# A change to a kernel

A Trainium2 kernel in raw Bass. Each change is traced through the code before it is run; then its result is given, and at the end why.

## The inputs

From the reference program:

~~~python
D_MODEL = 1024
BATCH = 1
SEQ = 1024
DEPTH = 2
DEC_BATCH = 1
DEC_SEQ = 32
PAST_LEN = 256
CHUNK = 64
Q_BLOCK = 128
N_A = (DEPTH + 1) // 2
N_B = DEPTH - N_A
PLE_DIM = 256
EPS = 1e-6
NEG = -1e30
H_A = 16
Q_RANK = 512
KV_RANK = 256
QK_NOPE = 64
QK_ROPE = 32
V_DIM = 64
ROPE_THETA = 10000.0
MLA_SCALE = (QK_NOPE + QK_ROPE) ** -0.5
H_B = 16
KV_H_B = 4
HD_B = 64
G_B = H_B // KV_H_B
FOX_SCALE = HD_B ** -0.5
FORGET_BIAS = 3.0
D_FF = ((8 * D_MODEL + 3 * 256 - 1) // (3 * 256)) * 256
kernel_name = "yoco_mla_fox_streaming_step"
_drawn_inputs = setup_inputs
def setup_inputs(seed: int = 0) -> dict:
    key = jax.random.key(seed)
    ks = iter(jax.random.split(key, 48))
    def nrm(shape, scale=1.0):
        return scale * jax.random.normal(next(ks), shape, jnp.float32)
    def gain(shape):
        return 1.0 + 0.05 * nrm(shape)
    d = D_MODEL
    return {
        "x_prompt": nrm((BATCH, SEQ, d)),
        "x_sample": nrm((DEC_BATCH, DEC_SEQ, d)),
        "p_prompt": nrm((DEPTH, BATCH, SEQ, PLE_DIM)),
        "p_sample": nrm((DEPTH, DEC_BATCH, DEC_SEQ, PLE_DIM)),
        "cache_ckv": nrm((N_A, DEC_BATCH, PAST_LEN, KV_RANK)),
        "cache_kr": nrm((N_A, DEC_BATCH, PAST_LEN, QK_ROPE)),
        "cache_k": nrm((DEC_BATCH, PAST_LEN, KV_H_B, HD_B)),
        "cache_v": nrm((DEC_BATCH, PAST_LEN, KV_H_B, HD_B)),
        "cache_logf": jax.nn.log_sigmoid(FORGET_BIAS + nrm((DEC_BATCH, PAST_LEN, H_B))),
        "w_dq": nrm((N_A, d, Q_RANK), d ** -0.5),
        "g_q": gain((N_A, Q_RANK)),
        "w_uq": nrm((N_A, Q_RANK, H_A * (QK_NOPE + QK_ROPE)), Q_RANK ** -0.5),
        "w_dkv": nrm((N_A, d, KV_RANK + QK_ROPE), d ** -0.5),
        "g_kv": gain((N_A, KV_RANK)),
        "w_uk": nrm((N_A, KV_RANK, H_A, QK_NOPE), KV_RANK ** -0.5),
        "w_uv": nrm((N_A, KV_RANK, H_A, V_DIM), KV_RANK ** -0.5),
        "w_oa": nrm((N_A, H_A * V_DIM, d), (H_A * V_DIM) ** -0.5),
        "g_shared": gain((d,)),
        "w_kb": nrm((d, KV_H_B * HD_B), d ** -0.5),
        "w_vb": nrm((d, KV_H_B * HD_B), d ** -0.5),
        "w_f": nrm((d, H_B), d ** -0.5),
        "b_f": FORGET_BIAS + 0.5 * nrm((H_B,)),
        "w_qb": nrm((N_B, d, H_B * HD_B), d ** -0.5),
        "w_ob": nrm((N_B, H_B * HD_B, d), (H_B * HD_B) ** -0.5),
        "g_mix_pre": gain((DEPTH, d)),
        "g_mix_post": gain((DEPTH, d)),
        "g_ffn_pre": gain((DEPTH, d)),
        "g_ffn_post": gain((DEPTH, d)),
        "w_gate": nrm((DEPTH, d, D_FF), d ** -0.5),
        "w_up": nrm((DEPTH, d, D_FF), d ** -0.5),
        "w_down": nrm((DEPTH, D_FF, d), D_FF ** -0.5),
        "w_ple": nrm((DEPTH, PLE_DIM, d), PLE_DIM ** -0.5),
        "g_ple_gate": gain((DEPTH, d)),
        "w_ple_gate": nrm((DEPTH, d, d), d ** -0.5),
        "g_ple_post": gain((DEPTH, d)),
    }
def setup_inputs(seed=0):
    import zlib
    import numpy as np
    out = dict(_drawn_inputs(seed))
    spreads = {}
    factors = {'g_ple_gate': 4.271}
    for name, (base, spread) in spreads.items():
        noise = np.random.default_rng([zlib.crc32(name.encode()), seed]).standard_normal(out[name].shape)
        drawn = base * np.exp(spread * noise) if base else spread * noise
        out[name] = __import__('jax').numpy.asarray(drawn.astype(out[name].dtype))
    for name, factor in factors.items():
        out[name] = (out[name] * factor).astype(out[name].dtype)
    return out
~~~

## The kernel

This version passes the check below. Parts that the changes do not touch are left out, as marked.

~~~python
from contextlib import ExitStack
import concourse.bass as bass
from concourse import mybir
F32 = mybir.dt.float32
F32R = mybir.dt.float32r
ACT = mybir.ActivationFunctionType
ALU = mybir.AluOpType
AX = mybir.AxisListType
P = 128
D = 1024
KD = D // P
SEQ, DEC, PAST = 1024, 32, 256
T = SEQ + DEC
TK = T + PAST
NB = 3
TB = T // NB
KB = 4
TKB = TK // KB
KT = (TK + P - 1) // P
H = 16
Q_RANK, KV_RANK, NOPE, ROPE, VD = 512, 256, 64, 32, 64
KVH, HD = 4, 64
PLE = 256
F = 2816
NF = F // P
EPS = 1e-6
NEG = -1e30
FOX_SCALE = HD ** -0.5
UW = 1024
LIN = [("dq", 4, "mix_pre0"), ("dkv", 2, "mix_pre0"), ("kr", 1, "mix_pre0"), ("uk", 2, None),
# ... lines 31 to 34 left out
GAINS = ["mix_pre0", "q", "mix_post0", "ffn_pre0", "ffn_post0", "ple_gate0", "ple_post0", "shared",
         "shared_v", "shared_v2", "mix_pre1", "mix_post1", "ffn_pre1", "ffn_post1", "ple_gate1",
         "ple_post1", "kv", "bf"]
GAIN_AT = {name: 8 * i for i, name in enumerate(GAINS)}
def unit_places():
    first, used, gained = {}, {}, {}
    at, use, gain = 0, [0, 0, 0], [0, 0, 0]
    for name, n, g in LIN:
        first[name], used[name], gained[name] = at, list(use), list(gain)
        at += n
        for u in range(n):
            s = u % 3 if name.startswith("ffn") else u % 2
            use[s] += 1
            if g is not None and s < 2:
                gain[s] += 1
    return first, used, gained, at
UNIT0, USED, GAINED, UNITS = unit_places()
GROUPS = [("dq", 12), ("dkv", 6), ("kr", 3), ("uk", 8 * KB), ("uv", 2 * KT), ("uq", 48), ("oa", 24),
          ("pe0", 24), ("pg0", 24), ("kb", 6), ("wf", 3), ("vb", 9), ("qb", 24), ("ob", 24),
          ("pe1", 24), ("pg1", 24)]
GROUP0 = {}
_at = 0
for _n, _c in GROUPS:
    GROUP0[_n] = _at
    _at += _c
LBANKS = 6
CHAIN = [("post", 0), ("post", 1), ("pre", 0), ("post", 2), ("pre", 1), ("pre", 2)]
NORMS = ([("s0", "pre", b) for b in range(NB)] + [("s1", "q", b) for b in range(NB)]
         + [("s1", "kv", b) for b in range(NB)]
         + [(s, k, b) for s in ("s2", "s3", "s4", "s5", "s6") for k, b in CHAIN]
         + [("s7", "post", b) for b in range(NB)])
NORM_AT = {n: i for i, n in enumerate(NORMS)}
POST_GAIN = {"s2": "mix_post0", "s3": "ffn_post0", "s4": "ple_post0", "s5": "mix_post1",
             "s6": "ffn_post1", "s7": "ple_post1"}
ORDER = [7, 0, 6, 1, 5, 4, 2, 8, 3]
STEPS = len(ORDER)
PAIR = 2 * STEPS
T_LAG = 3
PV_LAG, OUT_LAG = 2, 3
CHUNKS = []
for _s in range(PAIR):
    _i = ORDER[_s % STEPS]
    _n = 3 if _i == 8 else _i + 1
    CHUNKS += [(_s, _i, _k, min(4, _n - _k)) for _k in range(0, _n, 4)]
HC = len(CHUNKS) // 2
OUT_AFTER = {4: 0, 8: 1, 3: 2}
def chunk(c):
    s, i, k0, n = CHUNKS[c % (2 * HC)]
    last = k0 + n == (3 if i == 8 else i + 1)
    return s + c // (2 * HC) * PAIR, i, k0, n, last
def chunks_of(s):
    at = s // PAIR * 2 * HC
    return [at + c for c, x in enumerate(CHUNKS) if x[0] == s % PAIR]
D_AT = [16 + (9 * d) // 2 for d in range(24)]
PER_UNIT = {"dq": 3, "dkv": 3, "kr": 3, "uk": 4 * KB, "uv": KT, "uq": 6, "oa": 3, "pe0": 12, "pg0": 3,
            "kb": 3, "wf": 3, "vb": 9, "qb": 3, "ob": 3, "pe1": 12, "pg1": 3}
def group_after(name, slot, j):
    if name == "vb":
        return GROUP0[name] + 9
    return j * (2 * PER_UNIT[name]) + (GROUP0[name] + PER_UNIT[name] * (slot + 1))
HI_COUNT = [sum(n[1] != "post" for n in NORMS[:k + 1]) for k in range(len(NORMS))]
def build_program(nc, io):
    with ExitStack() as ctx:
        base = (nc.sbuf_base + 31) // 32 * 32
        end = nc.sbuf_usable_end
        def at(name, shape, dt, offset):
            n = 4
            for x in shape[1:]:
                n *= x
            n = (n + 31) // 32 * 32
            assert base + offset + n <= end, (name, base + offset + n - end)
            return nc.alloc_sbuf_tensor_at(name, shape, dt, offset=base + offset), offset + n
        res, o = at("residual", [P, KD, T], F32, 0)
        n_off = o
# ... lines 109 to 118 left out
        NGC = 8 * len(GAINS)
# ... lines 120 to 124 left out
        ident, o = at("ident", [P, P], F32, o)
# ... lines 126 to 133 left out
        assert o <= top
        cc, o = at("cached_latent", [P, 2, PAST], F32, scr + 4 * (2 * KD * TB + 4 * TB))
        krf, o = at("rope_key", [ROPE, T], F32, o)
        assert o <= top
# ... lines 138 to 141 left out
        praw, o = at("ple_raw", [P, 2, T], F32, scr)
        ph, o = at("ple_hi", [P, 2, T], F32R, o)
        pl, o = at("ple_lo", [P, 2, T], F32R, o)
        gt, o = at("gate", [P, 2, TB], F32, o)
        assert o <= top
        yo = scr - 4 * KD * T
        fz, o = at("forget_z", [H, T], F32, yo)
        fe, o = at("forget_e", [H, T], F32, o)
        fu, o = at("forget_u", [H, T], F32, o)
        fl, o = at("forget_l", [H, T], F32, o)
        flog, o = at("forget_log", [H, TK], F32, o)
        fcum, o = at("forget_cum", [H, TK], F32, o)
        qh, o = at("q_hi", [P, 2, T], F32R, attn_off)
        ql, o = at("q_lo", [P, 2, T], F32R, o)
        kh, o = at("k_hi", [P, 2, TK], F32R, o)
        kl, o = at("k_lo", [P, 2, TK], F32R, o)
        vh, o = at("v_hi", [P, 2, KT, VD], F32R, o)
        vl, o = at("v_lo", [P, 2, KT, VD], F32R, o)
        pr, o = at("probs", [P, 3, SEQ], F32, o)
        pth, o = at("probs_t_hi", [P, 2, 4, P], F32R, o)
        ptl, o = at("probs_t_lo", [P, 2, 4, P], F32R, o)
        nmx, o = at("neg_max", [P, 2], F32, o)
        rsum, o = at("row_sum", [P, 2], F32, o)
        rinv, o = at("row_inv", [P, 2], F32, o)
        assert o <= top
        rawoff = attn_off - 3 * UW * 4
        qraw, o = at("q_raw", [P, T], F32, rawoff)
        kraw, o = at("k_raw", [P, TK], F32, o)
        vraw, o = at("v_raw", [P, KT, VD], F32, o)
        assert o == attn_off
        ps = ctx.enter_context(nc.psum_tensor("ps", [P, 8, 512], F32))
        def sem(name):
            return ctx.enter_context(nc.semaphore(name))
        const_in = sem("const_in")
        ones_set = sem("ones_set")
        const_r = sem("const_r")
        x_in = [sem(f"x_in{b}") for b in range(NB)]
        w_raw = [sem(f"w_raw{s}") for s in range(3)]
        w_gain = [sem(f"w_gain{s}") for s in range(2)]
        w_hi = [sem(f"w_hi{s}") for s in range(3)]
        w_rdy = [sem(f"w_rdy{s}") for s in range(3)]
        lin_rd = sem("lin_rd")
# ... lines 184 to 201 left out
        at_kr, at_fix = sem("at_kr"), sem("at_fixed_rows")
        at_s, at_t, at_pv = sem("at_scores"), sem("at_turned"), sem("at_pv")
        at_nm, at_r, at_p, at_lo, at_olo = (sem("at_negmax"), sem("at_rinv"), sem("at_probs"),
                                            sem("at_pt_lo"), sem("at_o_lo"))
        at_e, at_hi, at_ohi = sem("at_exp"), sem("at_pt_hi"), sem("at_o_hi")
        fences = {e: sem(f"fence_{e}") for e in ("pe", "act", "dve", "pool", "sp")}
        def fence(eng, me, n):
            eng.drain().then_inc(fences[me], 1)
            for e, s in fences.items():
                if e != me:
                    eng.wait_ge(s, n)
        def bank(g):
            return g % LBANKS
        kA, vA, qA, qB, nck = io["kA"], io["vA"], io["qA"], io["qB"], io["nck"]
        def turned(c, buf):
            _, i, _, n, _ = chunk(c)
            v = ps[:, 4 + c % 2, :].rearrange("p (t q) -> p t q", q=P)
            if i < 8:
                return [(buf[:, c % 2, 0:n, :], v[:, 0:n, :])]
            return [(buf[:, c % 2, 0:2, 0:DEC], v[:, 0:2, 0:DEC]), (buf[0:DEC, c % 2, 2, 0:DEC], v[0:DEC, 2, 0:DEC])]
        def out_part(c, i, buf):
            _, tile, _, _, last = chunk(c)
            hp = c // HC
            rows = slice(64 * (hp % 2), 64 * (hp % 2) + 64)
            pair = i + (-1 if c < 0 else 0)
            part = OUT_AFTER[tile]
            cols, src = ((slice(512, SEQ), ps[0:VD, 7, :]), (slice(SEQ, T), ps[0:VD, 7, 0:DEC]),
                         (slice(0, 512), ps[0:VD, 6, :]))[part]
            return buf[rows, pair, cols], src, 3 * hp + part + 1
        def is_out(c):
            return chunk(c)[4] and chunk(c)[1] in OUT_AFTER
        block = ctx.enter_context(nc.Block())
        @block.sync
        def _(sp):
            def load_unit(name, slot, use, unit):
                if not (isinstance(use, int) and use == 0):
                    sp.wait_ge(w_rdy[slot], use)
                sp.dma_start(wraw[:, slot, :], io["units"][unit]).then_inc(w_raw[slot], 16)
            def lin_load(name, j):
                load_unit(name, j % 2, USED[name][j % 2] + j // 2, UNIT0[name] + j)
            def lin_load_pair(name, i):
                for s in range(2):
                    load_unit(name, s, i + USED[name][s], i * 2 + (UNIT0[name] + s))
            sp.dma_start(gains[:], io["gains"]).then_inc(const_in, 16)
            sp.dma_start(ident[:], io["ident"]).then_inc(const_in, 16)
            for b in range(NB):
                sp.dma_start(res[:, :, b * TB:(b + 1) * TB], io["xT"][:, :, b * TB:(b + 1) * TB]).then_inc(x_in[b], 16)
                if b == 0:
# ... lines 250 to 255 left out
            lin_load("dq", 3)
            for name in ("dkv", "kr"):
                for j in range(dict((n, c) for n, c, _ in LIN)[name]):
                    lin_load(name, j)
# ... lines 260 to 266 left out
            sp.dma_start(cs[:], io["cs"]).then_inc(tab_in, 16)
            def store(slot, dst, src, waits, count=1):
                for s, v in waits:
                    sp.wait_ge(s, v)
                sp.dma_start(dst, src).then_inc(st_out[slot], 16)
            for m in range(8):
                if m < 2:
# ... lines 274 to 296 left out
            def attn_loads(layer, h, first):
                if not first:
                    sp.wait_ge(at_split, h + layer * H)
                n = 0
                if layer == 0:
                    sp.dma_start(qraw[:], qA[h]).then_inc(at_raw, 16)
                    sp.dma_start(kraw[0:NOPE, :], io["kA_h"][h]).then_inc(at_raw, 16)
                    sp.dma_start(vraw[:, 0:KT - 1, :], io["vA_full"][h]).then_inc(at_raw, 16)
                    sp.dma_start(vraw[0:TK % P, KT - 1, :], io["vA_last"][h]).then_inc(at_raw, 16)
                else:
                    sp.dma_start(qraw[0:HD, :], qB[h]).then_inc(at_raw, 16)
                    sp.dma_start(kraw[HD:HD + 1, :], nck[h]).then_inc(at_raw, 16)
            def attn_loads_kv(kv):
                sp.dma_start(kraw[0:HD, 0:T], io["kT_h"][kv]).then_inc(at_raw, 16)
                sp.dma_start(kraw[0:HD, T:TK], io["ckT"][kv]).then_inc(at_raw, 16)
                sp.dma_start(vraw[:, 0:8, :], io["v_full"][kv]).then_inc(at_raw, 16)
                sp.dma_start(vraw[0:DEC, 8, :], io["v_new"][kv]).then_inc(at_raw, 16)
                sp.dma_start(vraw[DEC:P, 8, :], io["cv0"][kv]).then_inc(at_raw, 16)
                sp.dma_start(vraw[:, 9, :], io["cv1"][kv]).then_inc(at_raw, 16)
                sp.dma_start(vraw[0:DEC, 10, :], io["cv2"][kv]).then_inc(at_raw, 16)
            for r in range(2):
                rows = slice(NOPE + r * ROPE, NOPE + (r + 1) * ROPE)
# ... lines 319 to 386 left out
        def _(pool):
            LAST = {}
            def split(slot, use, gain, gained=None, free=None):
                raw = wraw[:, slot, :]
                pool.wait_ge(w_raw[slot], use * 16 + 16)
                if gain is not None:
                    g = gains[:, GAIN_AT[gain]:GAIN_AT[gain] + 8].unsqueeze(2).to_broadcast((P, 8, P))
                    raw8 = raw.rearrange("p (k m) -> p k m", k=8)
                    pool.tensor_tensor(raw8, raw8, g, ALU.mult).then_inc(w_gain[slot], 1)
                    pool.wait_ge(w_gain[slot], gained + 1)
                if free is not None:
                    pool.wait_ge(*free)
                pool.tensor_tensor(wh[:, slot, :], raw, ones[:, 0:1].to_broadcast((P, UW)), ALU.mult).then_inc(w_hi[slot], 1)
                pool.wait_ge(w_hi[slot], use + 1)
                pool.tensor_tensor(wl[:, slot, :], raw, wh[:, slot, :].bitcast(F32), ALU.subtract).then_inc(w_rdy[slot], 1)
            def lin_split(name, j, gain):
                s = j % 2
                split(s, USED[name][s] + j // 2, gain, GAINED[name][s] + j // 2, LAST.get(s))
                LAST[s] = (lin_rd, group_after(name, s, j // 2))
            def lin_split_loop(name, gain, n=4):
                for s in range(2):
                    split(s, USED[name][s], gain, GAINED[name][s], LAST.get(s))
                with pool.Fori(1, n) as i:
                    for s in range(2):
                        split(s, i + USED[name][s], gain, i + GAINED[name][s],
                              (lin_rd, (i - 1) * (2 * PER_UNIT[name]) + group_after(name, s, 0)))
                for s in range(2):
                    LAST[s] = (lin_rd, group_after(name, s, n - 1))
            def attn_split(layer, parity, h, first):
                pool.wait_ge(at_raw, h * 64 + 64 if layer == 0 else h * 144 + (16 * 4 * H - 144 * H + 144))
                if not first:
                    pool.wait_ge(at_pv, h * HC - HC)
                krows = NOPE if layer == 0 else HD + 1
                qrows = P if layer == 0 else HD
# ... lines 421 to 473 left out
                def tile(f, down_free):
                    split(0, f + (u[0] + 1), gain, f + (g[0] + 1), (fg_rd, f * 3 + (3 * f0 + 3)))
                    split(2, f + u[2], None, None, down_free)
                    split(1, f + (u[1] + 1), gain, f + (g[1] + 1), (fu_rd, f * 3 + (3 * f0 + 3)))
# ... lines 478 to 508 left out
        def _(pe):
            def three(out, ah, al, bh, bl, first, last):
                nc.tensor.matmul(out, ah, bh, start=first, stop=False)
                nc.tensor.matmul(out, ah, bl, start=False, stop=False)
                return nc.tensor.matmul(out, al, bh, start=False, stop=last)
            def wcols(slot, c0, n):
                return wh[:, slot, c0:c0 + n], wl[:, slot, c0:c0 + n]
            def bank_free(g):
                if not isinstance(g, int) or g >= LBANKS:
                    pe.wait_ge(lin_ev, g - (LBANKS - 1))
            def lin_unit(g0, b0, slot, use, xh, xl, K, heads, M, blocks, first_waits=()):
                pe.wait_ge(w_rdy[slot], use + 1)
                n = 0
                for m in range(heads):
                    for b, (c, w) in enumerate(blocks):
                        if m == 0 and first_waits:
                            for s, v in first_waits[b]:
                                pe.wait_ge(s, v)
# ... lines 527 to 533 left out
            TBL = [(b * TB, TB) for b in range(NB)]
            def lin_static(name, xh, xl, K=8, heads=1, M=P, blocks=TBL, waits=()):
                n = {nm: c for nm, c, _ in LIN}[name]
                per = heads * len(blocks)
                for j in range(n):
                    g = GROUP0[name] + j * per
                    lin_unit(g, g, j % 2, USED[name][j % 2] + j // 2, xh, xl, K, heads, M, blocks,
                             waits if j == 0 else ())
            def lin_loop(name, xh, xl, K=8, heads=1, waits=()):
                per = heads * NB
                for b in waits:
                    for s, v in b:
                        pe.wait_ge(s, v)
                with pe.Fori(0, 4) as i:
                    for s in range(2):
                        g = GROUP0[name] + s * per
                        lin_unit(i * (2 * per) + g, g, s, i + USED[name][s], xh, xl, K, heads, P, TBL)
            def norm(key, K):
                k = NORM_AT[key]
                pe.wait_ge(n_sq, k + 1)
                if k:
                    pe.wait_ge(n_rt, k)
                for j in range(K):
                    mm = nc.tensor.matmul(ps[:, 7, 0:TB], ones[:], sq[:, k % 2, j, :], start=(j == 0), stop=(j == K - 1))
                mm.then_inc(n_mm, 1)
            def norm_chain(s):
                for kind, b in CHAIN:
                    norm((s, kind, b), KD)
            def n_ready(s, kind="pre"):
                return [[(n_done, NORM_AT[s, kind, b] + 1)] for b in range(NB)]
# ... lines 564 to 567 left out
            lin_static("dkv", nh, nl)
            lin_static("kr", nh, nl, M=2 * ROPE)
            for kind, K in (("q", 4), ("kv", 2)):
                for b in range(NB):
                    norm(("s1", kind, b), K)
            fence(pe, "pe", 1)
            KBL = [(b * TKB, TKB) for b in range(KB)]
            lin_static("uk", cvh, cvl, K=2, heads=4, blocks=KBL)
            for half in range(2):
                pe.wait_ge(w_rdy[half], USED["uv"][half] + 1)
                for kt in range(KT):
                    g = GROUP0["uv"] + half * KT + kt
                    rows = min(P, TK - kt * P)
                    bank_free(g)
                    for k in range(2):
                        c = slice(kt * P, kt * P + rows)
                        bh, bl = wcols(half, k * 512, 512)
                        mm = three(ps[0:rows, bank(g), :], cvh[:, k, c], cvl[:, k, c], bh, bl, k == 0, k == 1)
                    mm.then_inc(lin_rd, 1)
            lin_loop("uq", nh, nl, K=4, heads=2)
            fence(pe, "pe", 2)
            def attn_pe(layer):
                rows = P if layer == 0 else HD + 1
                base_n = layer * H * STEPS
                def scores(pair_no, s, first):
                    hp, i = s // STEPS, ORDER[s % STEPS]
                    if s % STEPS == 0:
                        pe.wait_ge(at_split, pair_no * 2 + (layer * H + hp + 1))
                    if not (first and s < 2):
                        pe.wait_ge(at_e, pair_no * PAIR + (base_n + s - 1))
                    qc = slice(i * P, i * P + (P if i < 8 else DEC))
                    M = P if i < 8 else DEC
                    k0, k1 = (0, (i + 1) * P) if i < 8 else (SEQ, TK)
                    buf = 2 * (s % 2)
                    masked = i < 8 or layer == 1
                    nb = 0
                    c = k0
                    while c < k1:
                        w = min(512, k1 - c)
                        out = ps[0:M, buf + nb, 0:w]
                        dg = masked and (c + w == k1 if i < 8 else c == k0)
                        mm = three(out, qh[0:rows, hp, qc], ql[0:rows, hp, qc], kh[0:rows, hp, c:c + w],
                                   kl[0:rows, hp, c:c + w], True, not dg)
                        if dg:
                            dc = w - P if i < 8 else 0
                            mm = nc.tensor.matmul(ps[0:M, buf + nb, dc:dc + M], ident_r[0:M, 0:M],
                                                  mask_r[0:M, layer, 0:M], start=False, stop=True)
                        c += w
                        nb += 1
                    mm.then_inc(at_s, 1)
                base_c = layer * H * HC
                def turn_waits(i, c, first):
                    s, _, k0, _, _ = chunk(c)
                    if k0 == 0:
                        pe.wait_ge(at_p, i * PAIR + (base_n + s + 1))
                    if not (first and c < 2):
                        pe.wait_ge(at_lo, i * (2 * HC) + (base_c + c - 1))
                def turn(i, c, first):
                    s, tile, k0, n, _ = chunk(c)
                    M = P if tile < 8 else DEC
                    if tile < 8:
                        turn_waits(i, c, first)
                    for j in range(n):
                        kt = k0 + j
                        kr = P if (tile < 8 or kt < 2) else DEC
                        mm = nc.tensor.transpose(ps[0:kr, 4 + c % 2, j * P:j * P + M],
                                                 pr[0:M, s % 3, kt * P:kt * P + kr], ident[0:M, 0:M])
                    mm.then_inc(at_t, 1)
                def pv(i, c, first):
                    _, tile, k0, n, last = chunk(c)
                    hp = c // HC
                    if k0 == 0:
                        need = {7: 3 * hp - 1, 0: 3 * hp, 8: 3 * hp + 1}.get(tile)
                        if need is not None and not (first and need <= 0):
                            pe.wait_ge(at_olo, i * 6 + (3 * layer * H + need))
                    pe.wait_ge(at_lo, i * (2 * HC) + (base_c + c + 1))
                    M = P if tile < 8 else DEC
                    if tile < 8:
                        out = ps[0:VD, 6 + tile // 4, (tile % 4) * P:(tile % 4 + 1) * P]
                    else:
                        out = ps[0:VD, 7, 0:DEC]
                    for j in range(n):
                        kt = k0 + j
                        kr = P if (tile < 8 or kt < 2) else DEC
                        vt = kt if tile < 8 else 8 + kt
                        mm = three(out, vh[0:kr, hp % 2, vt, :], vl[0:kr, hp % 2, vt, :], pth[0:kr, c % 2, j, 0:M],
                                   ptl[0:kr, c % 2, j, 0:M], kt == 0, last and j == n - 1)
                    mm.then_inc(at_pv, 1)
                def pair(i, first, drain=False):
                    for s in range(T_LAG if drain else PAIR):
                        if not drain:
                            scores(i, s, first)
                        for c in chunks_of(s - T_LAG):
                            if c < 0 and first:
                                continue
                            sample = chunk(c)[1] == 8
# ... lines 664 to 666 left out
                            turn(i, c, first)
                            if (c >= PV_LAG or not first) and not sample:
                                pv(i, c - PV_LAG, first)
                    if drain:
                        for c in range(-PV_LAG, 0):
                            pv(i, c, False)
                pair(0, True)
                with pe.Fori(1, H // 2) as i:
                    pair(i, False)
# ... lines 676 to 682 left out
                def down(f, par, d):
                    m, b = d // NB, d % NB
                    if d == 0:
                        pe.wait_ge(w_rdy[2], f + (u[2] + 1))
                        pe.wait_ge(f_lo, f * 3 + (3 * f0 + 3))
                    if not (isinstance(f, int) and f == 0 and layer == 0 and d < 2):
                        pe.wait_ge(f_acc, f * 24 + (24 * f0 + d - 1))
                    mm = three(ps[:, 6 + d % 2, 0:TB], wh[:, 2, m * P:(m + 1) * P], wl[:, 2, m * P:(m + 1) * P],
                               hh[:, par, b * TB:(b + 1) * TB], hl[:, par, b * TB:(b + 1) * TB], True, True)
                    mm.then_inc(fd_rd, 1)
# ... lines 693 to 720 left out
            def tail_pe(layer):
                s0 = 2 + 3 * layer
                lin_loop(("oa", "ob")[layer], nh, nl)
                norm_chain(f"s{s0}")
                ffn_pe(layer)
                norm_chain(f"s{s0 + 1}")
                pe.wait_ge(p_lo, layer + 1)
                lin_static(f"pe{layer}", ph, pl, K=2, heads=4)
                lin_loop(f"pg{layer}", nh, nl, waits=n_ready(f"s{s0 + 1}"))
# ... lines 730 to 753 left out
        def _(act):
            def take(g, b, out, rows, w, func=ACT.Copy, **kw):
                act.wait_ge(lin_rd, g + 1)
                nc.scalar.activation(out, ps[0:rows, b, 0:w], func, **kw).then_inc(lin_ev, 1)
            SRC = {"q": (0, 4), "kv": (4, 2)}
            def squares(key, waits):
                k = NORM_AT[key]
                s, kind, b = key
# ... lines 762 to 770 left out
                else:
                    k0, K = SRC[kind]
                    src = y[:, k0:k0 + K, c]
                nc.scalar.activation(sq[:, k % 2, 0:K, :], src, ACT.Square).then_inc(n_sq, 1)
            def rest(key, hi_waits=()):
                k = NORM_AT[key]
                s, kind, b = key
# ... lines 778 to 783 left out
                if kind != "post":
# ... lines 785 to 794 left out
                    src = y[:, 6:8, c] if kind == "kv" else sq[:, k % 2, 0:K, :]
                    nc.scalar.activation(out, src, ACT.Copy).then_inc(n_hi, 1)
            def norms(keys, waits, hi_waits=()):
                last = None
                for key in keys:
                    squares(key, waits(key))
                    if last:
                        rest(last, hi_waits)
                    last = key
                rest(last, hi_waits)
            def chain_waits(ready):
                def waits(key):
                    s, kind, b = key
                    if kind == "post":
                        return ready[b]
                    return [(n_done, NORM_AT[s, "post", b] + 1)]
                return waits
# ... lines 812 to 818 left out
            for b in range(NB):
                g = GROUP0["kr"] + b
                take(g, bank(g), y[0:2 * ROPE, 6, b * TB:(b + 1) * TB], 2 * ROPE, TB)
            norms([("s1", "q", b) for b in range(NB)] + [("s1", "kv", b) for b in range(NB)],
                  lambda key: [(lin_ev, GROUP0["kr"] + 3)])
            act.wait_ge(cache_in, 16)
            nc.scalar.activation(cvh[:, :, T:TK], cc[:], ACT.Copy).then_inc(cc_hi, 1)
# ... lines 826 to 830 left out
                    g = GROUP0["uk"] + m * KB + b
                    take(g, bank(g), stg[:, m % 2, b * TKB:(b + 1) * TKB], P, TKB)
            for g in range(2 * KT):
                rows = min(P, TK - (g % KT) * P)
                act.wait_ge(st_out[g % 2], 16 * (4 + g // 2))
                take(GROUP0["uv"] + g, bank(GROUP0["uv"] + g), stg[0:rows, g % 2, 0:512], rows, 512)
            with act.Fori(0, 4) as i:
                for h in range(4):
                    act.wait_ge(st_out[h % 2], i * 32 + 16 * (4 + KT + h // 2))
                    for b in range(NB):
                        g = GROUP0["uq"] + h * NB + b
                        take(i * 12 + g, bank(g), stg[:, h % 2, b * TB:(b + 1) * TB], P, TB)
            fence(act, "act", 2)
            def attn_act(layer):
                base_n, base_c = layer * H * STEPS, layer * H * HC
                def exps(i, s, first):
                    tile = ORDER[s % STEPS]
                    M = P if tile < 8 else DEC
                    n = (tile + 1) * P if tile < 8 else TK - SEQ
                    act.wait_ge(at_nm, i * PAIR + (base_n + s + 1))
                    if not (first and s < 3):
                        act.wait_ge(at_t, i * (2 * HC) + (base_c + chunks_of(s - 3)[-1] + 1))
                    src = ps[0:M, 2 * (s % 2):2 * (s % 2) + 2, :].rearrange("p a b -> p (a b)")[:, 0:n]
                    nc.scalar.activation(pr[0:M, s % 3, 0:n], src, ACT.Exp, bias=nmx[0:M, s % 2:s % 2 + 1],
                                         accum_out=rsum[0:M, s % 2:s % 2 + 1]).then_inc(at_e, 1)
                def hi(i, c, first):
                    act.wait_ge(at_t, i * (2 * HC) + (base_c + c + 1))
                    if not (first and c < 2):
                        act.wait_ge(at_pv, i * (2 * HC) + (base_c + c - 1))
                    for dst, src in turned(c, pth):
                        last = nc.scalar.activation(dst, src, ACT.Copy)
                    last.then_inc(at_hi, 1)
                def outs(i, c):
                    if is_out(c):
                        dst, src, _ = out_part(c, i, nh)
                        act.wait_ge(at_pv, i * (2 * HC) + (base_c + c + 1))
                        nc.scalar.activation(dst, src, ACT.Copy).then_inc(at_ohi, 1)
                def pair(i, first, drain=False):
                    for s in range(T_LAG if drain else PAIR):
                        todo = [] if drain else [s]
                        for c in chunks_of(s - T_LAG):
                            if c >= 0 or not first:
                                hi(i, c, first)
                            if c >= OUT_LAG or not first:
                                outs(i, c - OUT_LAG)
                            while todo:
                                exps(i, todo.pop(), first)
                    if drain:
                        for c in range(-OUT_LAG, 0):
                            outs(i, c)
                pair(0, True)
                with act.Fori(1, H // 2) as i:
                    pair(i, False)
                pair(H // 2, False, True)
            attn_act(0)
            fence(act, "act", 3)
            def ffn_act(layer):
                f0 = layer * NF
                def tile(f, par, first):
                    for b in range(NB):
                        act.wait_ge(fg_rd, f * 3 + (3 * f0 + b + 1))
                        if not (first and layer == 0):
                            act.wait_ge(f_lo, f * 3 + (3 * f0 + b - 2))
                        nc.scalar.activation(sg[:, b, :], ps[:, b, 0:TB], ACT.Silu).then_inc(f_sg, 1)
                    for b in range(NB):
                        act.wait_ge(f_u, f * 3 + (3 * f0 + b + 1))
                        if not first:
                            if not (isinstance(f, int) and f + f0 < 2):
                                act.wait_ge(fd_rd, f * 24 + (24 * f0 - 24))
                        nc.scalar.activation(hh[:, par, b * TB:(b + 1) * TB], sg[:, b, :], ACT.Copy).then_inc(f_hi, 1)
# ... lines 901 to 925 left out
                def gates(i, first):
                    for n in range(2 * NB):
                        g = GROUP0[f"pg{layer}"] + n
                        if not (first and n < 2):
                            act.wait_ge(g_mul, i * 6 + (24 * layer + n - 1))
                        take(i * 6 + g, bank(g), gt[:, n % 2, :], P, TB, ACT.Sigmoid)
# ... lines 932 to 952 left out
            act.wait_ge(fx_a, 1)
            nc.scalar.activation(fe[:], fe[:], ACT.Exp, scale=-1.0).then_inc(fx_a, 1)
            act.wait_ge(fx_v, 1)
            nc.scalar.activation(fl[:], fu[:], ACT.Ln).then_inc(fx_a, 1)
# ... lines 957 to 972 left out
        def _(dve):
            V = nc.vector
            def norm(key):
# ... lines 976 to 979 left out
                K = {"q": 4, "kv": 2}.get(kind, KD)
                raw = sq[:, k % 2, 0:K, :]
                dve.wait_ge(n_rt, k + 1)
                V.reciprocal(rs[:, k % 2, :], rt[:, k % 2, :]).then_inc(n_rs, 1)
                dve.wait_ge(n_rs, k + 1)
                by = rs[:, k % 2, :].unsqueeze(1).to_broadcast((P, K, TB))
                if kind == "kv":
                    V.tensor_tensor(raw, src, by, ALU.mult).then_inc(kv_raw, 1)
                    dve.wait_ge(kv_raw, b + 1)
                    for j in range(K):
# ... lines 990 to 993 left out
                else:
                    V.tensor_tensor(raw, src, by, ALU.mult).then_inc(n_ap, 1)
                if kind == "post":
                    dve.wait_ge(n_ap, k + 1)
# ... lines 998 to 1011 left out
            dve.wait_ge(const_in, 48)
            V.tensor_copy(ident_r[:], ident[:])
            V.tensor_copy(mask_r[:], y[:, 0, 0:2 * P].rearrange("p (a q) -> p a q", a=2)).then_inc(const_r, 1)
            dve.wait_ge(tab_in, 16)
            for b in range(NB):
                c = slice(b * TB, (b + 1) * TB)
                dve.wait_ge(lin_ev, GROUP0["kr"] + b + 1)
                V.tensor_tensor(y[0:ROPE, 6, c], y[0:ROPE, 6, c], krt[0:ROPE, c], ALU.mult)
                V.tensor_tensor(krf[:, c], y[ROPE:2 * ROPE, 6, c], krt[ROPE:2 * ROPE, c], ALU.mult).then_inc(kr_a, 1)
                dve.wait_ge(kr_a, b + 1)
                V.tensor_tensor(krf[:, c], krf[:, c], y[0:ROPE, 6, c], ALU.add).then_inc(kr_done, 1)
            dve.wait_ge(kr_done, NB)
            for kind in ("q", "kv"):
                for b in range(NB):
                    norm(("s1", kind, b))
            dve.wait_ge(cc_hi, 1)
            V.tensor_tensor(cvl[:, :, T:TK], cc[:], cvh[:, :, T:TK].bitcast(F32), ALU.subtract).then_inc(cc_lo, 1)
            fence(dve, "dve", 1)
            dve.wait_ge(tab_in, 32)
            with dve.Fori(0, 4) as i:
                for h in range(4):
                    for b in range(NB):
                        c = slice(b * TB, (b + 1) * TB)
                        dve.wait_ge(lin_ev, i * 12 + (GROUP0["uq"] + h * NB + b + 1))
                        V.tensor_tensor(stg[:, h % 2, c], stg[:, h % 2, c], cs[:, c], ALU.mult).then_inc(q_done, 1)
            fence(dve, "dve", 2)
            def attention(layer):
                base_n, base_c = layer * H * STEPS, layer * H * HC
                def shape(s):
                    tile = ORDER[s % STEPS]
                    return (P, (tile + 1) * P) if tile < 8 else (DEC, TK - SEQ)
                def neg_max(i, s):
                    M, n = shape(s)
                    dve.wait_ge(at_s, i * PAIR + (base_n + s + 1))
                    src = ps[0:M, 2 * (s % 2):2 * (s % 2) + 2, :].rearrange("p a b -> p (a b)")[:, 0:n]
                    V.tensor_reduce(nmx[0:M, s % 2:s % 2 + 1], src, AX.X, ALU.max, negate=True).then_inc(at_nm, 1)
                def normalise(i, s):
                    M, n = shape(s)
                    dve.wait_ge(at_e, i * PAIR + (base_n + s + 1))
                    V.reciprocal(rinv[0:M, s % 2:s % 2 + 1], rsum[0:M, s % 2:s % 2 + 1]).then_inc(at_r, 1)
                    dve.wait_ge(at_r, i * PAIR + (base_n + s + 1))
                    V.tensor_scalar(pr[0:M, s % 3, 0:n], pr[0:M, s % 3, 0:n], rinv[0:M, s % 2:s % 2 + 1],
                                    None, ALU.mult).then_inc(at_p, 1)
                def lo(i, c):
                    dve.wait_ge(at_hi, i * (2 * HC) + (base_c + c + 1))
                    for (dst, src), (hi, _) in zip(turned(c, ptl), turned(c, pth)):
                        last = V.tensor_tensor(dst, src, hi.bitcast(F32), ALU.subtract)
                    last.then_inc(at_lo, 1)
                def outs(i, c):
                    if is_out(c):
                        dst, src, n = out_part(c, i, nl)
                        dve.wait_ge(at_ohi, i * 6 + (3 * layer * H + n))
                        V.tensor_tensor(dst, src, out_part(c, i, nh)[0].bitcast(F32), ALU.subtract).then_inc(at_olo, 1)
                def pair(i, first, drain=False):
                    for s in range(T_LAG if drain else PAIR):
                        if not drain:
                            neg_max(i, s)
                        todo = [s - 1] if (s >= 1 or not first) and not (drain and s > 0) else []
                        while todo:
                            normalise(i, todo.pop())
                        for c in chunks_of(s - T_LAG):
                            if c >= 0 or not first:
                                lo(i, c)
                            if c >= OUT_LAG or not first:
                                outs(i, c - OUT_LAG)
                    if drain:
                        for c in range(-OUT_LAG, 0):
                            outs(i, c)
                pair(0, True)
                with dve.Fori(1, H // 2) as i:
                    pair(i, False)
                pair(H // 2, False, True)
            def ffn(layer):
                f0 = layer * NF
                events = sorted([(p, "down", d) for d, p in enumerate(D_AT)]
                                + [(72 + 24 * (b + 1), "mul", b) for b in range(NB)]
                                + [(108 + 21 * b, "lo", b) for b in range(NB)])
                def down(f, d, first):
                    m, b = d // NB, d % NB
                    c = slice(b * TB, (b + 1) * TB)
                    dve.wait_ge(fd_rd, f * 24 + (24 * f0 + d + 1))
                    if first:
                        V.tensor_copy(y[:, m, c], ps[:, 6 + d % 2, 0:TB]).then_inc(f_acc, 1)
                    else:
                        V.tensor_tensor(y[:, m, c], ps[:, 6 + d % 2, 0:TB], y[:, m, c], ALU.add).then_inc(f_acc, 1)
                def tile(f, par, first, second=False):
                    for _, what, x in events:
# ... lines 1099 to 1102 left out
                        elif what == "mul":
                            dve.wait_ge(f_sg, f * 3 + (3 * f0 + x + 1))
                            dve.wait_ge(fu_rd, f * 3 + (3 * f0 + x + 1))
                            V.tensor_tensor(sg[:, x, :], ps[:, 3 + x, 0:TB], sg[:, x, :], ALU.mult).then_inc(f_u, 1)
                        else:
                            dve.wait_ge(f_hi, f * 3 + (3 * f0 + x + 1))
# ... lines 1109 to 1117 left out
            def tail(layer):
# ... lines 1119 to 1126 left out
                with dve.Fori(0, 4) as i:
                    for n in range(2 * NB):
                        c = slice((n % NB) * TB, (n % NB + 1) * TB)
                        dve.wait_ge(lin_ev, i * 6 + (GROUP0[f"pg{layer}"] + n + 1))
                        V.tensor_tensor(y[:, i * 2 + n // NB, c], gt[:, n % 2, :], y[:, i * 2 + n // NB, c],
                                        ALU.mult).then_inc(g_mul, 1)
            attention(0)
            fence(dve, "dve", 3)
# ... lines 1135 to 1139 left out
            def chained(ins):
                link[0] += 1
                ins.then_inc(fx_v, 1)
                dve.wait_ge(fx_v, link[0])
# ... lines 1144 to 1151 left out
            dve.wait_ge(cache_in, 32)
            def scan(cols, initial):
                n = cols.stop - cols.start
                chained(V.tensor_tensor_scan(fcum[:, cols], ones[0:H, 0:1].to_broadcast((H, n)), flog[:, cols],
                                             initial, ALU.mult, ALU.add))
# ... lines 1157 to 1166 left out
def _weight_units(np, w):
    def cols(m, width=P):
        r, c = m.shape
        return m.reshape(r // P, P, c // width, width).transpose(2, 1, 0, 3).reshape(c // width, P, -1)
    def packed(tiles, n):
        t, p, c = tiles.shape
        return tiles.reshape(t // n, n, p, c).transpose(0, 2, 1, 3).reshape(t // n, p, n * c)
    def padded(m):
        out = np.zeros((m.shape[0], P), m.dtype)
        out[:, :m.shape[1]] = m
        return cols(out)
    def swapped(m):
        return np.concatenate([m[..., ROPE // 2:], m[..., :ROPE // 2]], -1)
    uq = w["w_uq"][0].reshape(Q_RANK, H, NOPE + ROPE)
    uq = np.concatenate([uq, swapped(uq[..., NOPE:])], -1).reshape(Q_RANK, H * P)
    kr = w["w_dkv"][0][:, KV_RANK:]
    def ffn(i):
        g, u = cols(w["w_gate"][i]), cols(w["w_up"][i])
        d = w["w_down"][i].reshape(NF, P, D)
        order = [g[0], u[0]]
        for f in range(NF - 1):
            order += [g[f + 1], d[f], u[f + 1]]
        return np.stack(order + [d[NF - 1]])
    def moving(m, per):
        r, c = m.shape
        return m.reshape(r // P // per, per, P, c).transpose(0, 2, 1, 3).reshape(-1, P, per * c)
# ... lines 1193 to 1208 left out
    def tiles(v):
        return v.reshape(-1, P).T
    def eight(v, places):
        out = np.zeros((P, 8), v.dtype)
        t = tiles(v)
        for j, k in enumerate(places):
            out[:, j] = t[:, k]
        return out
# ... lines 1217 to 1219 left out
    cols = {"mix_pre0": eight(w["g_mix_pre"][0], every), "q": eight(w["g_q"][0], [0, 1, 2, 3] * 2),
            "mix_post0": eight(w["g_mix_post"][0], every), "ffn_pre0": eight(w["g_ffn_pre"][0], every),
            "ffn_post0": eight(w["g_ffn_post"][0], every), "ple_gate0": eight(w["g_ple_gate"][0], every),
            "ple_post0": eight(w["g_ple_post"][0], every), "shared": eight(w["g_shared"], every),
            "shared_v": eight(w["g_shared"], [0, 0, 1, 1, 2, 2, 3, 3]),
            "shared_v2": eight(w["g_shared"], [4, 4, 5, 5, 6, 6, 7, 7]),
# ... lines 1226 to 1244 left out
def kernel(**w):
# ... lines 1246 to 1249 left out
    krt, cs, masks, ident = _position_tables(np)
# ... lines 1251 to 1265 left out
    io = {n: nc.dram_tensor(n, a.shape, F32, kind="ExternalInput").ap() for n, a in arrays.items()}
    def dram(name, shape, kind="Internal"):
        io[name] = nc.dram_tensor(name, shape, F32, kind=kind).ap()
# ... lines 1269 to 1294 left out
    def rows(a):
        a = c(a.T)
        return a[None, :SEQ], a[None, SEQ:]
# ... lines 1298 to 1306 left out
~~~

## The check

Each version is built for the chip and then run in the instruction-level simulator with its race detector on. The run must end, and the outputs must be finite and agree with the reference within bounds. A version can fail by a data race, a semaphore race, a deadlock, NaN or inf, wrong values, a read of memory that it has not written, or a refusal by the build. The simulator fills memory that was never written with NaN and refuses most reads of bytes that still belong to an earlier tile. The race detector takes semaphore waits and drains, with what follows from them, as order. Queue order serves between TensorE's matmuls and transposes, except in the row-tile case below; on another engine it does not order a compute instruction's write after an earlier compute instruction's read, whatever the distance. It also counts as data races, when nothing orders them, two engines on one PSUM bank and 32-partition quadrant, reads included; two matmuls from different row tiles of one tiling mode into one bank and quadrant; and two Pool instructions in which different Q7 cores both read or both write the same 16 partitions, the cores being counted from each operand's start partition. A wait on an engine's compute instruction covers its earlier compute instructions. Most reads of SBUF or PSUM bytes last written under another tensor's name are refused, padding included.

## Change 1, to the kernel above

~~~diff
--- before.py
+++ after.py
@@ -66,7 +66,7 @@
 NORM_AT = {n: i for i, n in enumerate(NORMS)}
 POST_GAIN = {"s2": "mix_post0", "s3": "ffn_post0", "s4": "ple_post0", "s5": "mix_post1",
              "s6": "ffn_post1", "s7": "ple_post1"}
-ORDER = [7, 0, 6, 1, 5, 4, 2, 8, 3]
+ORDER = [7, 6, 0, 5, 1, 4, 8, 2, 3]
 STEPS = len(ORDER)
 PAIR = 2 * STEPS
 T_LAG = 3
@@ -77,7 +77,22 @@
     _n = 3 if _i == 8 else _i + 1
     CHUNKS += [(_s, _i, _k, min(4, _n - _k)) for _k in range(0, _n, 4)]
 HC = len(CHUNKS) // 2
-OUT_AFTER = {4: 0, 8: 1, 3: 2}
+KEYS = [(_i + 1) * P for _i in range(8)] + [DEC + PAST]
+S_BANK = {7: 0, 6: 2, 0: 0, 5: 2, 1: 0, 4: 0, 8: 2, 2: 3, 3: 2}
+PROB_AT = {_i: sum(KEYS[:_i]) for _i in range(9)}
+OUT_PARTS = sorted([(4, 5, 6, 7), (8,), (0, 1, 2, 3)], key=lambda _t: max(ORDER.index(_i) for _i in _t))
+OUT_AFTER = {max(_t, key=ORDER.index): _p for _p, _t in enumerate(OUT_PARTS)}
+PART_OF = {_i: _p for _p, _t in enumerate(OUT_PARTS) for _i in _t}
+def score_banks(s):
+    i = ORDER[s % STEPS]
+    return range(S_BANK[i], S_BANK[i] + (KEYS[i] + 511) // 512)
+def banks_before(s):
+    return next(t for t in range(s - 1, s - STEPS - 1, -1) if set(score_banks(t)) & set(score_banks(s)))
+def part_needed(tile, hp):
+    if tile != min(OUT_PARTS[PART_OF[tile]], key=ORDER.index):
+        return None
+    return (3 * hp + PART_OF[4] + 1 if tile == 8
+            else 3 * (hp - 1) + (PART_OF[8] if tile > 3 else PART_OF[0]) + 1)
 def chunk(c):
     s, i, k0, n = CHUNKS[c % (2 * HC)]
     last = k0 + n == (3 if i == 8 else i + 1)
@@ -157,12 +172,12 @@
         kl, o = at("k_lo", [P, 2, TK], F32R, o)
         vh, o = at("v_hi", [P, 2, KT, VD], F32R, o)
         vl, o = at("v_lo", [P, 2, KT, VD], F32R, o)
-        pr, o = at("probs", [P, 3, SEQ], F32, o)
+        pr, o = at("probs", [P, sum(KEYS)], F32, o)
         pth, o = at("probs_t_hi", [P, 2, 4, P], F32R, o)
         ptl, o = at("probs_t_lo", [P, 2, 4, P], F32R, o)
-        nmx, o = at("neg_max", [P, 2], F32, o)
-        rsum, o = at("row_sum", [P, 2], F32, o)
-        rinv, o = at("row_inv", [P, 2], F32, o)
+        nmx, o = at("neg_max", [P, STEPS], F32, o)
+        rsum, o = at("row_sum", [P, STEPS], F32, o)
+        rinv, o = at("row_inv", [P, STEPS], F32, o)
         assert o <= top
         rawoff = attn_off - 3 * UW * 4
         qraw, o = at("q_raw", [P, T], F32, rawoff)
@@ -225,9 +240,12 @@
             rows = slice(64 * (hp % 2), 64 * (hp % 2) + 64)
             pair = i + (-1 if c < 0 else 0)
             part = OUT_AFTER[tile]
-            cols, src = ((slice(512, SEQ), ps[0:VD, 7, :]), (slice(SEQ, T), ps[0:VD, 7, 0:DEC]),
-                         (slice(0, 512), ps[0:VD, 6, :]))[part]
+            cols, src = ((slice(SEQ, T), ps[0:VD, 7, 0:DEC]) if tile == 8 else
+                         (slice(512, SEQ), ps[0:VD, 7, :]) if tile > 3 else (slice(0, 512), ps[0:VD, 6, :]))
             return buf[rows, pair, cols], src, 3 * hp + part + 1
+        def score_tile(tile):
+            M = P if tile < 8 else DEC
+            return ps[0:M, 0:4, :].rearrange("p a b -> p (a b)")[:, 512 * S_BANK[tile]:512 * S_BANK[tile] + KEYS[tile]]
         def is_out(c):
             return chunk(c)[4] and chunk(c)[1] in OUT_AFTER
         block = ctx.enter_context(nc.Block())
@@ -593,12 +611,12 @@
                     hp, i = s // STEPS, ORDER[s % STEPS]
                     if s % STEPS == 0:
                         pe.wait_ge(at_split, pair_no * 2 + (layer * H + hp + 1))
-                    if not (first and s < 2):
-                        pe.wait_ge(at_e, pair_no * PAIR + (base_n + s - 1))
+                    if not (first and banks_before(s) < 0):
+                        pe.wait_ge(at_e, pair_no * PAIR + (base_n + banks_before(s) + 1))
                     qc = slice(i * P, i * P + (P if i < 8 else DEC))
                     M = P if i < 8 else DEC
                     k0, k1 = (0, (i + 1) * P) if i < 8 else (SEQ, TK)
-                    buf = 2 * (s % 2)
+                    buf = S_BANK[i]
                     masked = i < 8 or layer == 1
                     nb = 0
                     c = k0
@@ -631,13 +649,14 @@
                         kt = k0 + j
                         kr = P if (tile < 8 or kt < 2) else DEC
                         mm = nc.tensor.transpose(ps[0:kr, 4 + c % 2, j * P:j * P + M],
-                                                 pr[0:M, s % 3, kt * P:kt * P + kr], ident[0:M, 0:M])
+                                                 pr[0:M, PROB_AT[tile] + kt * P:PROB_AT[tile] + kt * P + kr],
+                                                 ident[0:M, 0:M])
                     mm.then_inc(at_t, 1)
                 def pv(i, c, first):
                     _, tile, k0, n, last = chunk(c)
                     hp = c // HC
                     if k0 == 0:
-                        need = {7: 3 * hp - 1, 0: 3 * hp, 8: 3 * hp + 1}.get(tile)
+                        need = part_needed(tile, hp)
                         if need is not None and not (first and need <= 0):
                             pe.wait_ge(at_olo, i * 6 + (3 * layer * H + need))
                     pe.wait_ge(at_lo, i * (2 * HC) + (base_c + c + 1))
@@ -846,13 +865,12 @@
                 def exps(i, s, first):
                     tile = ORDER[s % STEPS]
                     M = P if tile < 8 else DEC
-                    n = (tile + 1) * P if tile < 8 else TK - SEQ
+                    k = s % STEPS
                     act.wait_ge(at_nm, i * PAIR + (base_n + s + 1))
-                    if not (first and s < 3):
-                        act.wait_ge(at_t, i * (2 * HC) + (base_c + chunks_of(s - 3)[-1] + 1))
-                    src = ps[0:M, 2 * (s % 2):2 * (s % 2) + 2, :].rearrange("p a b -> p (a b)")[:, 0:n]
-                    nc.scalar.activation(pr[0:M, s % 3, 0:n], src, ACT.Exp, bias=nmx[0:M, s % 2:s % 2 + 1],
-                                         accum_out=rsum[0:M, s % 2:s % 2 + 1]).then_inc(at_e, 1)
+                    if not (first and s < STEPS):
+                        act.wait_ge(at_t, i * (2 * HC) + (base_c + chunks_of(s - STEPS)[-1] + 1))
+                    nc.scalar.activation(pr[0:M, PROB_AT[tile]:PROB_AT[tile] + KEYS[tile]], score_tile(tile), ACT.Exp,
+                                         bias=nmx[0:M, k:k + 1], accum_out=rsum[0:M, k:k + 1]).then_inc(at_e, 1)
                 def hi(i, c, first):
                     act.wait_ge(at_t, i * (2 * HC) + (base_c + c + 1))
                     if not (first and c < 2):
@@ -1037,21 +1055,19 @@
             fence(dve, "dve", 2)
             def attention(layer):
                 base_n, base_c = layer * H * STEPS, layer * H * HC
-                def shape(s):
-                    tile = ORDER[s % STEPS]
-                    return (P, (tile + 1) * P) if tile < 8 else (DEC, TK - SEQ)
                 def neg_max(i, s):
-                    M, n = shape(s)
+                    k, tile = s % STEPS, ORDER[s % STEPS]
+                    M = P if tile < 8 else DEC
                     dve.wait_ge(at_s, i * PAIR + (base_n + s + 1))
-                    src = ps[0:M, 2 * (s % 2):2 * (s % 2) + 2, :].rearrange("p a b -> p (a b)")[:, 0:n]
-                    V.tensor_reduce(nmx[0:M, s % 2:s % 2 + 1], src, AX.X, ALU.max, negate=True).then_inc(at_nm, 1)
+                    V.tensor_reduce(nmx[0:M, k:k + 1], score_tile(tile), AX.X, ALU.max, negate=True).then_inc(at_nm, 1)
                 def normalise(i, s):
-                    M, n = shape(s)
+                    k, tile = s % STEPS, ORDER[s % STEPS]
+                    M = P if tile < 8 else DEC
+                    p = pr[0:M, PROB_AT[tile]:PROB_AT[tile] + KEYS[tile]]
                     dve.wait_ge(at_e, i * PAIR + (base_n + s + 1))
-                    V.reciprocal(rinv[0:M, s % 2:s % 2 + 1], rsum[0:M, s % 2:s % 2 + 1]).then_inc(at_r, 1)
+                    V.reciprocal(rinv[0:M, k:k + 1], rsum[0:M, k:k + 1]).then_inc(at_r, 1)
                     dve.wait_ge(at_r, i * PAIR + (base_n + s + 1))
-                    V.tensor_scalar(pr[0:M, s % 3, 0:n], pr[0:M, s % 3, 0:n], rinv[0:M, s % 2:s % 2 + 1],
-                                    None, ALU.mult).then_inc(at_p, 1)
+                    V.tensor_scalar(p, p, rinv[0:M, k:k + 1], None, ALU.mult).then_inc(at_p, 1)
                 def lo(i, c):
                     dve.wait_ge(at_hi, i * (2 * HC) + (base_c + c + 1))
                     for (dst, src), (hi, _) in zip(turned(c, ptl), turned(c, pth)):
~~~

### Trace

1. The diff, hunk by hunk.
 - `ORDER` becomes `[7, 6, 0, 5, 1, 4, 8, 2, 3]`. This changes `CHUNKS` and every step and chunk index.
 - `OUT_AFTER` becomes a derived table. `KEYS`, `S_BANK`, `PROB_AT`, `PART_OF`, `score_banks`, `banks_before` and `part_needed` are new.
 - `probs` becomes `[P, sum(KEYS)]`. `neg_max`, `row_sum` and `row_inv` get nine columns.
 - `out_part` picks columns by tile. `score_tile` gives the PSUM view of a step's scores in banks 0 to 3.
 - `scores` waits on `at_e` for `banks_before(s)` and writes from `S_BANK[i]`.
 - `turn` reads `pr` at `PROB_AT`. `pv` takes its `at_olo` need from `part_needed`.
 - `exps` waits on `at_t` nine steps back. `neg_max` and `normalise` use per-tile places.
 - `PV_LAG, OUT_LAG = 2, 3` and `T_LAG = 3` are not touched.

2. Tables. Chunk numbers for head 0 are: tile 7 has 0, 1; tile 6 has 2, 3; tile 0 has 4; tile 5 has 5, 6; tile 1 has 7; tile 4 has 8, 9; tile 8 has 10; tile 2 has 11; tile 3 has 12. `HC` stays 13. In the old order tile 2 had 10 and tile 8 had 11. The last positions of the parts are 5, 6 and 8, so `OUT_AFTER` is `{4: 0, 8: 1, 3: 2}` as before. `part_needed` gives 3hp-1 for tile 7, 3hp for tile 0 and 3hp+1 for tile 8, the old three values. The tables are consistent with each other.

3. Score banks. Do two steps meet in a bank? Tiles 7 and 4 use banks 0, 1; tiles 6 and 5 use 2, 3; tiles 0 and 1 use 0; tile 8 and tile 3 use 2; tile 2 uses 3.
 - s=5 (tile 4) waits for the exp of s=4. s=7 (tile 2, bank 3) waits for s=3. s=8 (tile 3, bank 2) waits for s=6.
 - s=9 (tile 7) waits for s=5. s=10 (tile 6) waits for s=8. The count on `at_e` covers all earlier exps.
 - Each exp waited for its own `at_nm`, so the VectorE read of the bank is finished too. The search always ends, because t = s-9 is the same tile. For s=0 it gives t=-4, which skips the wait only on the first pair.
 The Trainium skill makes two engines in one bank and quadrant an error, and these waits keep them apart.

4. Probabilities and statistics. `PROB_AT` is the running sum of `KEYS`, total 4608 + 288 = 4896 floats, so places do not overlap. A place is rewritten at s+9. `exps` then waits on `at_t` for the last chunk of step s, and those transposes followed `at_p`, which followed the read of `rsum`. For `nmx`, `neg_max(s+9)` follows `at_s` of s+9, whose `banks_before` exp is no earlier than s itself, so the bias has been read. Reads of `pr` in `turn` use the same offsets as the writes. `probs` grows by 1824 floats, 7296 bytes; `top` and `attn_off` sit in left-out lines, so the total cannot be formed.

5. Score-side progress. s=5 now waits for the exp of the step just before it. Does ScalarE reach `exps(4)` without needing s=5? In its trip 4 it calls `hi` for chunk 2 first, which needs `turn(2)`; TensorE issues that in its trip 4, after `scores(4)`. `hi(2)` also needs `pv(0)`, which follows `turn(2)`. Nothing there depends on `scores(5)`, so this tighter wait can be met.

6. Output-side progress. Tile 8 has moved next to tile 4, and both accumulate in bank 7. On which instructions does `pv` of tile 8 depend?
 - In `pv`, for c=10, `k0 == 0` and `need = part_needed(8, 0)` = 3·0 + 0 + 1 = 1. The escape `first and need <= 0` is false, so `pe.wait_ge(at_olo, 1)` is issued for layer 0, first pair.
 - `at_olo` is incremented only by `.then_inc(at_olo, 1)` in VectorE's `outs`. The first chunk with `is_out` true is c=9, the last of tile 4.
 - VectorE's `pair` runs `lo(i, c)` and then `outs(i, c - OUT_LAG)`. With `OUT_LAG` 3, `outs(9)` comes at c=12, behind `lo(12)`.

7. What does `lo(12)` need? `dve.wait_ge(at_hi, 13)`, that is ScalarE's `hi(12)`. `hi(12)` issues `act.wait_ge(at_pv, ... base_c + c - 1)` = 11. One increment is made per `pv`, so 11 means that `pv(0)` to `pv(10)` have finished. `pv(10)` is the instruction group that waits for `at_olo` 1.
 ScalarE has its own copy of the problem: its `outs(9)`, which raises `at_ohi`, also stands behind `hi(12)`.

8. Could `pv(10)` be released by another route? On TensorE `turn(12)` is issued and then `pv(i, c - PV_LAG)` = `pv(10)`, since tile 3 is not the sample. The left-out lines after `sample` are reached with `chunk(c)[1] == 8`, that is at c=10; whatever they issue there, `pv(10)` still contains its own wait on `at_olo`, and no earlier `is_out` chunk exists in the run. If `pv(10)` were issued sooner it would still wait for `outs(9)`. The printed engine programs have no other increment of `at_olo`.
 The cycle is `pv(10)` → `outs(9)` → `lo(12)` → `hi(12)` → `pv(10)`.

9. Does the same chain explain why the old order ran? There tile 8 was c=11: `pv(11)` needed `outs(9)`, `lo(12)`, `hi(12)` and then `pv(10)`, which was tile 2 with no need. One chunk of distance separated them. In general `outs(c)` needs `pv(c+1)`, so a part that must wait for `outs(c)` may not start at c+1. The other starts in the new order: tile 7 of head 1 is c=13, needs two outputs, i.e. `outs(10)`, which needs `pv(11)`; tile 0 of head 1 is c=17, needs `outs(12)`, which needs `pv(13)`. Those two can be met; only tile 8 closes on itself.

10. Forecast. Bank sharing, place reuse and the index tables are closed by the waits in steps 3 and 4, and the space total remains open because of the left-out lines. The cycle of steps 6 to 8 does not depend on the schedule: it is met in the first pair of layer 0, at head 0's tile 8, before any later fault could show. TensorE, ScalarE and VectorE are expected to stop with `at_olo` at 0, `at_pv` at 10 and `at_hi` at 12. A deadlock is forecast.

Verdict before the run: it deadlocks (chance of passing: 3 in 100).

### Result

The version deadlocked.

~~~text
DeadlockException: Deadlock detected!
simulate(): machine quiescent with 23 timeline(s) still parked — deadlock:
  core 0 I-1008: parked on SemWait { wait: SyncWait { sync_type: semaphore, id: 163, ant_name: Some("at_pv"), wait_mode: sem_ge_reg, wait_value: None, wait_reg: Some("Pool_tmp_1005") }, receive_overhead_ns: 35 }
  core 0 I-11799: parked on SemWait { wait: SyncWait { sync_type: semaphore, id: 170, ant_name: Some("at_pt_hi"), wait_mode: sem_ge_imm, wait_value: Some(13), wait_reg: None }, receive_overhead_ns: 7 }
[cut]
~~~

## Trying a fix

Steps 6 to 8 found it. The line parked on `at_pt_hi` at 13 is VectorE's `lo(12)`; the register wait on `at_pv` names a Pool temporary, and the rest is cut. `outs(9)` must precede the waits for `pv(10)`: `OUT_LAG` 2 puts it behind `hi(11)` and `lo(11)`.

~~~diff
--- before.py
+++ after.py
@@ -71,5 +71,5 @@
 PAIR = 2 * STEPS
 T_LAG = 3
-PV_LAG, OUT_LAG = 2, 3
+PV_LAG, OUT_LAG = 2, 2
 CHUNKS = []
 for _s in range(PAIR):
~~~

`outs(9)` now follows `hi(11)`, which already waits for `at_pv` 10, the count that `outs(9)` itself needs. So `outs(c)` depends only on `pv(c)`, and `pv(10)` can pass. At the pair boundary `outs` runs on without a gap from chunk 20 to -5, and the drain covers -2 and -1. No wait is loosened and no space is added. The risk left is a race that the deadlock hid, likely around the sample tile's left-out lines. Chance of passing: 89 in 100.

The patched version passed the check.

The run confirms that `OUT_LAG` 2 ends the deadlock and the check finds no race behind it; the patched version was not run on a chip. The patch cures the fault and keeps the new `ORDER`. It gives up one chunk of slack before each `outs`. "`outs(c)` depends only on `pv(c)`" is too narrow: it also stands behind `hi(c+2)` or `lo(c+2)`, hence `turn(c+2)`. Calling `outs` before `hi` and `lo` would be another place.

## Why change 1 failed

The rule comes from two printed lines: `outs(c)` stands behind `hi(c + OUT_LAG)`, and `hi(c)` waits for `pv(c-2)`. With `OUT_LAG` 3, `outs(c)` therefore needs `pv(c+1)`. Before the change tile 2, which waits for no output, lay between tiles 4 and 8.

A chip would hang too: the waits form a cycle, and the Trainium skill (Debugging Trainium Hangs) counts unsatisfiable semaphore waits as a cause of hangs.

The trace in hindsight. The forecast was right, and steps 6 to 8 decided it. Step 1 is too wide where it says that every step and chunk index changes: tiles 7, 4 and 3 keep steps 0, 5 and 8 and their chunks. The message's 13 fits the predicted `at_hi` of 12. Step 9's rule recounts correctly for `OUT_LAG` 3: tile 7 of head 1 needs `pv(11)` before chunk 13, tile 0 needs `pv(13)` before chunk 17. The space total left open in step 4 is settled: the build went through, and the patched version keeps the 4896 floats. Step 5's claim is supported, since the run got as far as `lo(12)`. Step 8 touched left-out lines at the sample chunk but did not lean on them.

To carry over. When tiles are reordered in a software pipeline with fixed lags, recompute for each wait on an earlier tile's output how many chunks must lie between the two. Here, with `OUT_LAG` 3, the output of chunk c needs `pv(c+1)`, so a tile that waits for it cannot start at the next chunk unless the lag is shortened or `outs` is called before `hi` and `lo`.
